# A change to a kernel

A Trainium2 kernel in Tile. Each change is traced through the code before it is run; then its result is given, and at the end why.

## The inputs

From the reference program:

~~~python
D_MODEL = 1024
BATCH = 1
SEQ = 512
DEPTH = 2
CHUNK = 64
SGU_GROUPS = 4
SGU_GROUP_DIM = 64
SGU_WIDTH = SGU_GROUPS * SGU_GROUP_DIM
SGU_BLOCK = 128
RET_HEADS = 4
RET_KDIM = 64
RET_VDIM = 64
POOL_WINDOWS = (2, 4, 8, 16)
POOL_GROUP_DIM = 64
POOL_WIDTH = 4 * POOL_GROUP_DIM
MLA_HEADS = 4
MLA_Q_RANK = 256
MLA_KV_RANK = 128
MLA_NOPE_DIM = 64
MLA_ROPE_DIM = 32
MLA_V_DIM = 64
Q_BLOCK = 128
ROPE_BASE = 10000.0
N_BRANCH = 4
BRANCH_WIDTH = 256
D_FF = 2816
PLE_DIM = 256
ALPHA = (2 * DEPTH) ** 0.25
BETA = (8 * DEPTH) ** -0.25
LN_EPS = 1e-5
RMS_EPS = 1e-6
GN_EPS = 1e-5
IN_SIZES = (SGU_WIDTH, SGU_WIDTH,
            RET_HEADS * RET_KDIM, RET_HEADS * RET_KDIM, RET_HEADS * RET_VDIM, RET_HEADS * RET_VDIM,
            POOL_WIDTH,
            MLA_Q_RANK, MLA_KV_RANK, MLA_ROPE_DIM,
            N_BRANCH * D_MODEL)
IN_COLS = sum(IN_SIZES)
kernel_name = 'hybrid_gated_streaming_block'
~~~

The reference program's inputs, by name, type and shape:

~~~text
x: float32 [1, 512, 1024]
p: float32 [2, 1, 512, 256]
positions: int32 [1, 512]
ffn1_up: float32 [2, 1024, 5632]
ffn1_down: float32 [2, 2816, 1024]
ln1_g: float32 [2, 1024]
ln1_b: float32 [2, 1024]
w_in: float32 [2, 1024, 6304]
sgu_ln_g: float32 [2, 256]
sgu_ln_b: float32 [2, 256]
sgu_w: float32 [2, 4, 128, 128]
sgu_b: float32 [2, 4, 128]
pool_w: float32 [2, 4, 64, 64]
pool_scale: float32 [2, 256]
mla_q_norm: float32 [2, 256]
mla_kv_norm: float32 [2, 128]
mla_w_uq: float32 [2, 256, 384]
mla_w_ukv: float32 [2, 128, 512]
w_branch: float32 [2, 4, 256, 1024]
w_out: float32 [2, 1024, 1024]
ln2_g: float32 [2, 1024]
ln2_b: float32 [2, 1024]
ffn2_up: float32 [2, 1024, 5632]
ffn2_down: float32 [2, 2816, 1024]
w_ple_gate: float32 [2, 1024, 1024]
w_ple: float32 [2, 256, 1024]
ln3_g: float32 [2, 1024]
ln3_b: float32 [2, 1024]
~~~

## The kernel

This version passes the check below.

~~~python
import math
from contextlib import ExitStack
import numpy as np
import concourse.bass as bass
import concourse.tile as tile
from concourse import mybir
F32 = mybir.dt.float32
F32R = mybir.dt.float32r
I32 = mybir.dt.int32
AF = mybir.ActivationFunctionType
ALU = mybir.AluOpType
AX = mybir.AxisListType
PSUM = bass.MemoryType.PSUM
DRAM = bass.MemoryType.DRAM
P = 128
D = 1024
KD = D // P
T2 = 7
LATE = 4
SEQ = 512
NT = SEQ // P
DEPTH = 2
NFF = 22
ALPHA2 = 2.0 * float(np.float32((2 * DEPTH) ** 0.25))
CHUNKS = ((0, 10), (10, 22))
GELU_C = math.sqrt(2.0 / math.pi)
QSCALE = float(np.float32(96.0 ** -0.5))
class Chain:
    def __init__(self, gen):
        self.gen, self.ready, self.done = gen, 0.0, False
class Weave:
    def __init__(self):
        self.now, self.chains, self.depth = 0.0, [], 0
    def tick(self, us):
        self.now += us
        if self.depth == 0:
            for c in list(self.chains):
                if not c.done and c.ready <= self.now:
                    self.step(c)
    def step(self, c):
        self.depth += 1
        try:
            wait = next(c.gen)
            c.ready = self.now + wait
        except StopIteration:
            c.done = True
            self.chains.remove(c)
        self.depth -= 1
    def spawn(self, gen):
        c = Chain(gen)
        self.chains.append(c)
        self.step(c)
        return c
    def need(self, *cs):
        for c in cs:
            while not c.done:
                self.now = max(self.now, c.ready)
                self.step(c)
class Trunk:
    def __init__(self, tc, ctx, t):
        self.tc, self.nc, self.t = tc, tc.nc, t
        pool = lambda *a, **k: ctx.enter_context(tc.tile_pool(*a, **k))
        self.const = pool(name="const", bufs=1)
        self.ring = pool(name="ring", bufs=1)
        self.small = pool(name="small", bufs=4)
        self.dram = pool(name="dram", bufs=1, space=DRAM)
        self.psum = pool(name="psum", bufs=8, space=PSUM)
        c = self.const
        self.xh = c.tile([P, KD, SEQ], F32R, tag="xh", name="xh")
        self.xl = c.tile([P, KD, SEQ], F32R, tag="xl", name="xl")
        self.ident = c.tile([P, P], F32, tag="ident", name="ident")
        self.mhalf = c.tile([P, 8], F32, tag="mhalf", name="mhalf")
        self.st, self.ln = {}, []
        self.scratch = [self.dram.tile([P, D], F32, tag=f"xs{i}", name=f"xs{i}") for i in range(NT)]
        self.w = Weave()
    def bank(self, name, shape=None):
        return self.psum.tile(shape or [P, 512], F32, tag="b", name=name)
    def weights(self, src, n=1024):
        s = self.ring.tile([P, 1024], F32, tag="stage", name="stage", bufs=3)
        h = self.ring.tile([P, 1024], F32R, tag="whi", name="whi", bufs=6)
        lo = self.ring.tile([P, 1024], F32R, tag="wlo", name="wlo", bufs=6)
        self.nc.sync.dma_start(out=s[:, :n], in_=src)
        self.split(h[:, :n], lo[:, :n], s[:, :n])
        return h, lo
    def mm3(self, ps, lh, ll, rh, rl, start, stop):
        mm = self.nc.tensor.matmul
        mm(ps, lh, rl, start=start, stop=False)
        mm(ps, ll, rh, start=False, stop=False)
        mm(ps, lh, rh, start=False, stop=stop)
        self.w.tick(3 * max(ps.free_size() / 2370.0, 0.105))
    def mm(self, ps, l, r, start, stop):
        self.nc.tensor.matmul(ps, l, r, start=start, stop=stop)
        self.w.tick(max(ps.free_size() / 597.0, 0.212))
    def transpose(self, ps, src):
        self.nc.tensor.transpose(ps, src, self.ident)
        self.w.tick(0.107)
    def split(self, hi, lo, src):
        self.nc.scalar.copy(hi, src)
        self.nc.vector.tensor_tensor(lo, src, hi.bitcast(F32), op=ALU.subtract)
    def load(self, out, in_):
        self.nc.sync.dma_start(out=out, in_=in_)
    def rstd(self, var, eps, n, name):
        nc = self.nc
        r = self.small.tile([P, n], F32, tag="rs" + name, name="rs" + name)
        nc.vector.tensor_scalar(r, var, eps, None, op0=ALU.add)
        nc.gpsimd.tensor_tensor(r, r, self.mhalf[:, :n], op=ALU.pow)
        return r
    def begin(self, up, fp):
        ws = [[self.ring.tile([P, 1024], F32R, tag=q, name=q, bufs=6) for q in ("whi", "wlo")] for _ in range(4)]
        raw = [fp.tile([P, 1024], F32, tag="h", name=f"w0_{q}", bufs=12) for q in range(4)]
        ps = [self.bank("up") for _ in range(4)]
        for kk in range(KD // 2):
            ks, c = slice(2 * kk, 2 * kk + 2), slice(256 * kk, 256 * kk + 256)
            x = fp.tile([P, 2, SEQ], F32, tag="h", name=f"x0_{kk}", bufs=12)
            def weight(q):
                self.nc.sync.dma_start(out=raw[q][:, c], in_=up[q // 2, q % 2][:, c])
                self.split(ws[q][0][:, c], ws[q][1][:, c], raw[q][:, c])
            weight(0)
            for j in range(2):
                self.nc.sync.dma_start(out=x[:, j, :], in_=self.t["xT"][:, 2 * kk + j, :])
                self.split(self.xh[:, 2 * kk + j, :], self.xl[:, 2 * kk + j, :], x[:, j, :])
            for q in range(1, 4):
                weight(q)
        for kk in range(KD // 2):
            for w, p in zip(ws, ps):
                for k in (2 * kk, 2 * kk + 1):
                    c = slice(k * P, (k + 1) * P)
                    self.mm3(p, w[0][:, c], w[1][:, c], self.xh[:, k, :], self.xl[:, k, :], k == 0, k == KD - 1)
        return ps
    def constants(self):
        self.load(self.ident, self.t["ident"])
        self.nc.gpsimd.memset(self.mhalf, -0.5)
        self.trig()
    def trig(self):
        nc, t, c = self.nc, self.t, self.const
        NF = 48
        self.cos = c.tile([P, NT, NF], F32, tag="cos", name="cos")
        self.sin = c.tile([P, NT, NF], F32, tag="sin", name="sin")
        two_pi = 2.0 * math.pi
        def parts(v):
            out = []
            for _ in range(2):
                m, e = math.frexp(v)
                q = math.floor(m * 4096) / 4096 * 2.0 ** e
                out.append(q)
                v -= q
            return out + [v]
        A, B = two_pi * 2048, two_pi
        a1, a2, a3 = parts(A)
        b1, b2, b3 = parts(B)
        magic = 12582912.0
        v = nc.vector
        with self.tc.tile_pool(name="trig", bufs=1) as tp:
            pi = tp.tile([P, NT], I32, tag="pi", name="pi")
            nc.sync.dma_start(out=pi, in_=t["pos"])
            fr = tp.tile([P, NF], F32, tag="fr", name="fr")
            nc.sync.dma_start(out=fr, in_=t["freq"].partition_broadcast(P))
            pf = tp.tile([P, NT], F32, tag="pf", name="pf")
            v.tensor_copy(pf, pi)
            mk = lambda n: tp.tile([P, NT, NF], F32, tag=n, name=n)
            r, k, s, e = mk("r"), mk("k"), mk("s"), mk("e")
            v.tensor_tensor(r, pf.unsqueeze(2).to_broadcast([P, NT, NF]),
                            fr.unsqueeze(1).to_broadcast([P, NT, NF]), op=ALU.mult)
            def rnd(src, scale):
                v.tensor_scalar(k, src, scale, magic, op0=ALU.mult, op1=ALU.add)
                v.tensor_scalar(k, k, -magic, None, op0=ALU.add)
            rnd(r, 1.0 / A)
            v.scalar_tensor_tensor(r, k, -a1, r, op0=ALU.mult, op1=ALU.add)
            v.scalar_tensor_tensor(r, k, -a2, r, op0=ALU.mult, op1=ALU.add)
            v.tensor_scalar(e, k, a3, None, op0=ALU.mult)
            v.tensor_tensor(s, r, e, op=ALU.subtract)
            rnd(s, 1.0 / B)
            v.scalar_tensor_tensor(r, k, -b1, r, op0=ALU.mult, op1=ALU.add)
            v.scalar_tensor_tensor(r, k, -b2, r, op0=ALU.mult, op1=ALU.add)
            v.tensor_tensor(r, r, e, op=ALU.subtract)
            v.scalar_tensor_tensor(r, k, -b3, r, op0=ALU.mult, op1=ALU.add)
            lim = 3.1415925
            v.tensor_scalar(r, r, -lim, lim, op0=ALU.max, op1=ALU.min)
            nc.scalar.activation(self.sin, r, AF.Sin)
            nc.scalar.activation(s, r, AF.Sin, scale=0.5)
            v.tensor_tensor(s, s, s, op=ALU.mult)
            v.tensor_scalar(self.cos, s, -2.0, 1.0, op0=ALU.mult, op1=ALU.add)
    def load_res(self, z, src):
        for i in range(NT):
            self.load(z[i], src[i])
    def load_gb(self, g, b, l, which):
        self.load(g, self.t[f"ln{which}_g"][l].partition_broadcast(P))
        self.load(b, self.t[f"ln{which}_b"][l].partition_broadcast(P))
    def stats(self, z, i, half):
        if half == 0:
            self.st[i] = self.small.tile([P, 2, 6], F32, tag="st", name="st", bufs=5)
        self.nc.vector.bn_stats(self.st[i][:, half, :], z[:, half * 512:(half + 1) * 512])
    def norm(self, z, i, g, b, last):
        nc = self.nc
        mv = self.small.tile([P, 2], F32, tag="mv", name="mv")
        nc.vector.bn_aggr(mv, self.st[i])
        r = self.rstd(mv[:, 1:2], 4e-5, 1, "ln")
        cols = [slice(j * 512, (j + 1) * 512) for j in range(2)]
        for c in cols:
            nc.vector.scalar_tensor_tensor(z[:, c], z[:, c], mv[:, 0:1], g[:, c], op0=ALU.subtract, op1=ALU.mult)
        for j, c in enumerate(cols):
            nc.vector.scalar_tensor_tensor(z[:, c], z[:, c], r[:, 0:1], b[:, c], op0=ALU.mult, op1=ALU.add)
            if last:
                nc.sync.dma_start(out=self.t["out"][i][:, c], in_=z[:, c])
        if last:
            return
        self.load(self.scratch[i], z)
        for j in range(2):
            yield 8.5 if j == 0 else 1.0
            ps = self.bank("lnT", [P, 4, P])
            for q in range(4):
                k = 4 * j + q
                self.transpose(ps[:, q, :], z[:, k * P:(k + 1) * P])
            sl = (slice(None), slice(4 * j, 4 * j + 4), slice(i * P, (i + 1) * P))
            self.split(self.xh[sl], self.xl[sl], ps)
    def ready(self, *toks):
        if self.ln:
            self.w.need(*(self.ln[i] for i in toks))
    def up_mm(self, ps, w, c0, c1):
        for k in range(KD):
            s = slice(k * P, (k + 1) * P)
            self.mm3(ps[:, c0:c1], w[0][:, s], w[1][:, s], self.xh[:, k, c0:c1], self.xl[:, k, c0:c1],
                     k == 0, k == KD - 1)
    def ffn(self, l, which, res, last):
        nc, t = self.nc, self.t
        up, dn = t[f"up{which}"][l], t[f"dn{which}"][l]
        with ExitStack() as ctx:
            if which == 2:
                pp = ctx.enter_context(self.tc.tile_pool(name=f"ple{l}", bufs=1, reuse_waits="tile"))
                pt = self.load_p(l, pp)
            fp = ctx.enter_context(self.tc.tile_pool(name=f"ffn{l}{which}", bufs=1, reuse_waits="tile"))
            z = [fp.tile([P, D], F32, tag=f"z{i}", name=f"z{i}") for i in range(NT)]
            g, b = [fp.tile([P, D], F32, tag=q, name=q) for q in ("lng", "lnb")]
            def load_rows():
                self.load_res(z, res)
                self.load_gb(g, b, l, 1 if which == 1 else 3)
            if l or which == 2:
                load_rows()
            if which == 2:
                self.ple(l, z, pp, pt)
            lead = 2 if which == 1 else 0
            alpha = ALPHA2 if which == 1 else None
            h = {}
            def finish(tt, pa, pb):
                sa = fp.tile([P, SEQ], F32, tag="sa", name="sa", bufs=2)
                hm = fp.tile([P, SEQ], F32, tag="hm", name="hm", bufs=2)
                ht = fp.tile([P, 2, SEQ], F32R, tag="h", name="h", bufs=12)
                nc.scalar.activation(sa, pa, AF.Silu)
                nc.vector.tensor_tensor(hm, sa, pb, op=ALU.mult)
                self.split(ht[:, 0, :], ht[:, 1, :], hm)
                h[tt] = ht
            def accumulate(i, half, ps):
                zs = z[i][:, half * 512:(half + 1) * 512]
                if alpha is not None and first:
                    nc.vector.scalar_tensor_tensor(zs, zs, alpha, ps, op0=ALU.mult, op1=ALU.add)
                else:
                    nc.vector.tensor_tensor(zs, zs, ps, op=ALU.add)
                if tail:
                    self.stats(z[i], i, half)
            for ci, (k0, k1) in enumerate(CHUNKS):
                first, tail = ci == 0, ci == len(CHUNKS) - 1
                tt = k0
                if first and lead:
                    if l == 0:
                        ps = self.begin(up, fp)
                        self.constants()
                        load_rows()
                    else:
                        ws = [self.weights(up[q // 2, q % 2]) for q in range(4)]
                        ps = [self.bank("up") for _ in range(4)]
                        for c0 in (0, 256):
                            self.ready(c0 // P, c0 // P + 1)
                            for w, p in zip(ws, ps):
                                self.up_mm(p, w, c0, c0 + 256)
                    for q in range(lead):
                        finish(q, ps[2 * q], ps[2 * q + 1])
                    tt = lead
                while tt < k1:
                    ps = []
                    for ab in range(2):
                        w = self.weights(up[tt, ab])
                        p = self.bank("up")
                        self.up_mm(p, w, 0, SEQ)
                        ps.append(p)
                    finish(tt, *ps)
                    tt += 1
                for half in range(2):
                    ps = [self.bank(f"dn{i}") for i in range(NT)]
                    pairs = list(range(k0 // 2, k1 // 2))
                    late = pairs[-LATE:] if tail and half else []
                    def mm(pr, w, i):
                        for j in range(2):
                            k = 2 * pr + j
                            s, m = slice(i * P, (i + 1) * P), slice(j * 512, (j + 1) * 512)
                            self.mm3(ps[i], h[k][:, 0, s], h[k][:, 1, s], w[0][:, m], w[1][:, m],
                                     k == k0, k == k1 - 1)
                    for pr in pairs:
                        if pr in late:
                            continue
                        w = self.weights(dn[pr, half])
                        for i in range(NT):
                            mm(pr, w, i)
                    if late:
                        ws = [self.weights(dn[pr, half]) for pr in late]
                        self.ln = []
                        for i in range(NT):
                            for pr, w in zip(late, ws):
                                mm(pr, w, i)
                            accumulate(i, half, ps[i])
                            self.ln.append(self.w.spawn(self.norm(z[i], i, g, b, last)))
                    else:
                        for i in range(NT):
                            accumulate(i, half, ps[i])
    def load_p(self, l, pp):
        ps_ = pp.tile([P, 2, SEQ], F32, tag="ps", name="ps_")
        ph = pp.tile([P, 2, SEQ], F32R, tag="ph", name="ph")
        pl = pp.tile([P, 2, SEQ], F32R, tag="pl", name="pl")
        self.load(ps_, self.t["pT"][l])
        self.split(ph, pl, ps_)
        return ph, pl
    def ple(self, l, z, pp, pt):
        nc, t = self.nc, self.t
        ph, pl = pt
        for half in range(2):
            wp = self.weights(t["wple"][l, half])
            pws = []
            for i in range(NT):
                s = slice(i * P, (i + 1) * P)
                pw = self.bank("pw")
                for k in range(2):
                    m = slice(k * 512, (k + 1) * 512)
                    self.mm3(pw, ph[:, k, s], pl[:, k, s], wp[0][:, m], wp[1][:, m], k == 0, k == 1)
                pws.append(pw)
            for i, pg in self.tok_proj("pg", t["wpg"][l, :, half], 512):
                tg = pp.tile([P, 512], F32, tag="tg", name="tg", bufs=2)
                nc.scalar.activation(tg, pg, AF.Tanh, scale=0.5)
                nc.vector.scalar_tensor_tensor(tg, tg, 1.0, pws[i], op0=ALU.add, op1=ALU.mult)
                zs = z[i][:, half * 512:(half + 1) * 512]
                nc.vector.scalar_tensor_tensor(zs, zs, ALPHA2, tg, op0=ALU.mult, op1=ALU.add)
    def tok_proj(self, name, src, n):
        ws = [self.weights(src[pr], 2 * n) for pr in range(4)]
        for i in range(NT):
            self.ready(i)
            s = slice(i * P, (i + 1) * P)
            ps = self.bank(name)
            for k in range(KD):
                w, m = ws[k // 2], slice((k % 2) * n, (k % 2 + 1) * n)
                self.mm3(ps[:, :n], self.xh[:, k, s], self.xl[:, k, s], w[0][:, m], w[1][:, m],
                         k == 0, k == KD - 1)
            yield i, ps
    def rope(self, o, x, i, half, col, pool, nh):
        c = self.cos[:, i, col:col + half].unsqueeze(1).to_broadcast([P, nh, half])
        s = self.sin[:, i, col:col + half].unsqueeze(1).to_broadcast([P, nh, half])
        tt = pool.tile([P, 2, nh, half], F32, tag="t2", name="rt", bufs=T2)
        t1, t2 = tt[:, 0], tt[:, 1]
        x1, x2, o1, o2 = x[:, :, :half], x[:, :, half:], o[:, :, :half], o[:, :, half:]
        v = self.nc.vector
        v.tensor_tensor(t1, x2, s, op=ALU.mult)
        v.tensor_tensor(t2, x1, s, op=ALU.mult)
        v.tensor_tensor(o1, x1, c, op=ALU.mult)
        v.tensor_tensor(o2, x2, c, op=ALU.mult)
        v.tensor_tensor(o1, o1, t1, op=ALU.subtract)
        v.tensor_tensor(o2, o2, t2, op=ALU.add)
    def to_feature(self, y, src, i):
        ps = self.bank("yT", [P, 2, P])
        for k in range(2):
            self.transpose(ps[:, k, :], src[:, k * P:(k + 1) * P])
        sl = (slice(None), slice(0, 2), slice(i * P, (i + 1) * P))
        self.split(y[0][sl], y[1][sl], ps)
    def mix(self, l, res):
        nc, t, tc = self.nc, self.t, self.tc
        spawn, need = self.w.spawn, self.w.need
        with tc.tile_pool(name=f"mixo{l}", bufs=1, reuse_waits="tile") as op:
            def pair(b):
                return [op.tile([P, 2, SEQ], F32R, tag=f"y{j}", name=f"y{b}{j}", bufs=3) for j in range(2)]
            accs = {}
            def branch(b, y, final=None):
                for f in range(KD):
                    if f % 4 == 0:
                        wb = self.weights(t["wbr"][l, b, f // 4])
                    w = self.weights(t["wg"][l, f, b])
                    ps = self.bank("gate")
                    self.up_mm(ps, w, 0, SEQ)
                    tg = op.tile([P, SEQ], F32, tag="gate", name="gate", bufs=3)
                    nc.scalar.activation(tg, ps, AF.Tanh, scale=0.5)
                    ps = self.bank("br")
                    for k in range(2):
                        m = slice((2 * (f % 4) + k) * P, (2 * (f % 4) + k + 1) * P)
                        self.mm3(ps, wb[0][:, m], wb[1][:, m], y[0][:, k, :], y[1][:, k, :], k == 0, k == 1)
                    if f not in accs:
                        accs[f] = op.tile([P, SEQ], F32, tag=f"acc{f}", name=f"acc{f}")
                        nc.vector.scalar_tensor_tensor(accs[f], tg, 1.0, ps, op0=ALU.add, op1=ALU.mult)
                        continue
                    pr = op.tile([P, SEQ], F32, tag="pr", name="pr", bufs=2)
                    nc.vector.scalar_tensor_tensor(pr, tg, 1.0, ps, op0=ALU.add, op1=ALU.mult)
                    nc.vector.tensor_tensor(accs[f], accs[f], pr, op=ALU.add)
                    if final is not None:
                        self.split(final[:, 0, f, :], final[:, 1, f, :], accs[f])
            with tc.tile_pool(name=f"chain{l}", bufs=1, reuse_waits="tile") as cp:
                y0, y2, y1 = pair(0), pair(2), pair(1)
                c0 = self.sgu(l, cp, y0)
                c2 = self.pooling(l, cp, y2)
                c1 = self.retention(l, cp, y1)
                need(*c2)
                branch(2, y2)
                need(c0)
                y3 = pair(3)
                c3 = self.mla(l, cp, y3)
                branch(0, y0)
                need(c1[0])
                need(*c1[1])
                branch(1, y1)
                need(c3[0])
                need(*c3[1])
            with tc.tile_pool(name=f"tail{l}", bufs=1, reuse_waits="tile") as mp:
                mg = mp.tile([P, 2, KD, SEQ], F32R, tag="mg", name="mg")
                z = [mp.tile([P, D], F32, tag=f"z{i}", name=f"z{i}") for i in range(NT)]
                g, b_ = [mp.tile([P, D], F32, tag=q, name=q) for q in ("lng", "lnb")]
                self.load_res(z, res)
                self.load_gb(g, b_, l, 2)
                branch(3, y3, mg)
                for half in range(2):
                    ps = [self.bank(f"wo{i}") for i in range(NT)]
                    def mm(pr, w, i):
                        for k in (2 * pr, 2 * pr + 1):
                            s, m = slice(i * P, (i + 1) * P), slice((k % 2) * 512, (k % 2 + 1) * 512)
                            self.mm3(ps[i], mg[:, 0, k, s], mg[:, 1, k, s], w[0][:, m], w[1][:, m],
                                     k == 0, k == KD - 1)
                    def add(i):
                        zs = z[i][:, half * 512:(half + 1) * 512]
                        nc.vector.scalar_tensor_tensor(zs, zs, ALPHA2, ps[i], op0=ALU.mult, op1=ALU.add)
                        self.stats(z[i], i, half)
                    late = [0, 1, 2, 3][-LATE:] if half else []
                    for pr in range(4 - len(late)):
                        w = self.weights(t["wo"][l, pr, half])
                        for i in range(NT):
                            mm(pr, w, i)
                    ws = {pr: self.weights(t["wo"][l, pr, half]) for pr in late}
                    if half:
                        self.ln = []
                    for i in range(NT):
                        for pr in late:
                            mm(pr, ws[pr], i)
                        add(i)
                        if half:
                            self.ln.append(spawn(self.norm(z[i], i, g, b_, False)))
    def mla(self, l, cp, y):
        nc, t = self.nc, self.t
        v = nc.vector
        gn = cp.tile([P, 384], F32, tag="gn", name="gn")
        self.load(gn[:, :256], t["mla_q_norm"][l].partition_broadcast(P))
        self.load(gn[:, 256:], t["mla_kv_norm"][l].partition_broadcast(P))
        qT = cp.tile([P, 4, SEQ], F32, tag="big8", name="qT", bufs=3)
        kT = cp.tile([P, 4, SEQ], F32, tag="big8", name="kT", bufs=3)
        kpe = cp.tile([P, NT, 32], F32, tag="kpe", name="kpe")
        vs = cp.tile([P, NT, 4, 64], F32, tag="t4", name="vs", bufs=2)
        def heads(i, ps):
            s = slice(i * P, (i + 1) * P)
            ss = self.small.tile([P, 2], F32, tag="ss", name="ss")
            cn = cp.tile([P, 384], F32, tag="t2", name="cn", bufs=T2)
            nc.scalar.activation(cn[:, :256], ps[:, :256], AF.Square, accum_out=ss[:, 0:1])
            nc.scalar.activation(cn[:, 256:], ps[:, 256:384], AF.Square, accum_out=ss[:, 1:2])
            v.tensor_scalar(ss[:, 0:1], ss[:, 0:1], 1.0 / 256, None, op0=ALU.mult)
            v.tensor_scalar(ss[:, 1:2], ss[:, 1:2], 1.0 / 128, None, op0=ALU.mult)
            r = self.rstd(ss, 1e-6, 2, "rm")
            v.scalar_tensor_tensor(cn[:, :256], ps[:, :256], r[:, 0:1], gn[:, :256], op0=ALU.mult, op1=ALU.mult)
            v.scalar_tensor_tensor(cn[:, 256:], ps[:, 256:384], r[:, 1:2], gn[:, 256:], op0=ALU.mult, op1=ALU.mult)
            self.rope(kpe[:, i:i + 1, :], ps[:, 384:416].unsqueeze(1), i, 16, 32, cp, 1)
            yield 5.5
            pt = self.bank("cT", [P, 3, P])
            for k in range(3):
                self.transpose(pt[:, k, :], cn[:, k * P:(k + 1) * P])
            ch = cp.tile([P, 3, P], F32R, tag="t2", name="ch", bufs=T2)
            cl = cp.tile([P, 3, P], F32R, tag="t2", name="cl", bufs=T2)
            self.split(ch, cl, pt)
            if not up:
                up.extend((self.weights(t["w_uq"][l], 768), self.weights(t["w_ukv"][l], 512)))
            wq, wkv = up
            yield 2.5
            pq = self.bank("pq", [P, 4, 96])
            for k in range(2):
                m = slice(384 * k, 384 * k + 384)
                self.mm3(pq.rearrange("p h d -> p (h d)"), ch[:, k, :], cl[:, k, :], wq[0][:, m], wq[1][:, m],
                         k == 0, k == 1)
            qs = cp.tile([P, 4, 96], F32, tag="t2", name="qs", bufs=T2)
            nc.scalar.copy(qs[:, :, :64], pq[:, :, :64])
            self.rope(qs[:, :, 64:], pq[:, :, 64:], i, 16, 32, cp, 4)
            pk = self.bank("pk", [P, 4, P])
            self.mm3(pk.rearrange("p h d -> p (h d)"), ch[:, 2, :], cl[:, 2, :], wkv[0][:, :512], wkv[1][:, :512],
                     True, True)
            ks = cp.tile([P, 4, 96], F32, tag="t2", name="ks", bufs=T2)
            nc.scalar.copy(ks[:, :, :64], pk[:, :, :64])
            nc.gpsimd.tensor_copy(ks[:, :, 64:], kpe[:, i, :].unsqueeze(1).to_broadcast([P, 4, 32]))
            v.tensor_copy(vs[:, i], pk[:, :, 64:])
            yield 3.0
            for src, dst, sc in ((qs, qT, QSCALE), (ks, kT, 1.0)):
                pt = self.bank("qkT", [P, 4, P])
                for h in range(4):
                    self.transpose(pt[:96, h, :], src[:, h, :])
                nc.scalar.activation(dst[:96, :, s], pt[:96], AF.Copy, scale=sc)
        def finish(i, pv, sm):
            v.reciprocal(sm, sm)
            yt = cp.tile([P, 4, 64], F32, tag="t2", name="yt", bufs=T2)
            v.tensor_tensor(yt, pv, sm.unsqueeze(2).to_broadcast([P, 4, 64]), op=ALU.mult)
            yield 1.5
            self.to_feature(y, yt.rearrange("p h e -> p (h e)"), i)
        def attend(ready):
            yield 3.0
            a, bq = [], []
            items = [(i, h) for i in range(NT) for h in range(4)]
            state = {}
            for step in range(len(items) + 2):
                if step < len(items):
                    i, h = items[step]
                    n = (i + 1) * P
                    self.w.need(*ready[:i + 1])
                    sc = self.bank("sc")
                    self.mm(sc[:, :n], qT[:96, h, i * P:n], kT[:96, h, :n], True, True)
                    if h == 0:
                        state[i] = (self.small.tile([P, 4], F32, tag="sm", name="sm"), self.bank("pv", [P, 4, 64]))
                    sm = state[i][0]
                    v.memset(sc[0:64, n - 64:n], -1e30)
                    mx = self.small.tile([P, 1], F32, tag="mx", name="mx")
                    v.tensor_reduce(mx, sc[:, :n], axis=AX.X, op=ALU.max, negate=True)
                    pr = cp.tile([P, SEQ], F32, tag="t2", name="pr", bufs=T2)
                    nc.scalar.activation(pr[:, :n], sc[:, :n], AF.Exp, bias=mx, accum_out=sm[:, h:h + 1])
                    a.append((i, h, pr))
                if bq:
                    i, h, pT = bq.pop(0)
                    sm, pv = state[i]
                    for j in range(i + 1):
                        self.mm(pv[:, h, :], pT[:, j * P:(j + 1) * P], vs[:, j, h, :], j == 0, j == i)
                    if h == 3:
                        fin.append(self.w.spawn(finish(i, pv, sm)))
                if step >= 1 and step <= len(items):
                    i, h, pr = a.pop(0)
                    n = (i + 1) * P
                    pt = self.bank("prT")
                    for j in range(i + 1):
                        self.transpose(pt[:, j * P:(j + 1) * P], pr[:, j * P:(j + 1) * P])
                    pT = cp.tile([P, SEQ], F32, tag="t2", name="pT", bufs=T2)
                    v.tensor_copy(pT[:, :n], pt[:, :n])
                    bq.append((i, h, pT))
                yield 3.0
        fin = []
        up = []
        ready = [self.w.spawn(heads(i, ps)) for i, ps in self.tok_proj("mlap", t["wm"][l], 416)]
        return self.w.spawn(attend(ready)), fin
    def retention(self, l, cp, y):
        nc, t = self.nc, self.t
        v = nc.vector
        dec = cp.tile([P, 4, P], F32, tag="dec", name="dec")
        dk = cp.tile([P, 3, 4], F32, tag="dk", name="dk")
        st = [cp.tile([P, 2, P], F32, tag=f"state{i}", name=f"state{i}") for i in range(3)]
        kz = cp.tile([P, 4, SEQ], F32, tag="big8", name="kz", bufs=3)
        qf = cp.tile([P, 2, SEQ], F32, tag="t4", name="qf", bufs=2)
        ke = cp.tile([P, 3, 256], F32, tag="ke", name="ke")
        self.load(dec, t["decay"])
        self.load(dk, t["decay_row"])
        nc.gpsimd.memset(kz[64:, 0:4:2, :], 0.0)
        nc.gpsimd.memset(kz[:64, 1:4:2, :], 0.0)
        for q in st:
            nc.gpsimd.memset(q[:64, :, 64:], 0.0)
            nc.gpsimd.memset(q[64:, :, :64], 0.0)
        def per_head(j, i):
            return dk[:, j, :].unsqueeze(2).to_broadcast([P, 4, 64])
        def heads(i, ps):
            s = slice(i * P, (i + 1) * P)
            qk = cp.tile([P, 8, 64], F32, tag="t2", name="qk", bufs=T2)
            self.rope(qk, ps.rearrange("p (h d) -> p h d", d=64), i, 32, 0, cp, 8)
            if i < 3:
                v.tensor_tensor(ke[:, i, :].rearrange("p (h d) -> p h d", d=64), qk[:, 4:, :], per_head(0, i), op=ALU.mult)
            yield 4.0
            pt = self.bank("rT", [P, 4, P])
            for k in range(4):
                self.transpose(pt[:, k, :], qk[:, 2 * k:2 * k + 2, :].rearrange("p h d -> p (h d)"))
            nc.scalar.copy(qf[:, :, s], pt[:, 0:2, :])
            nc.scalar.copy(kz[:64, 0:4:2, s], pt[:64, 2:4, :])
            nc.scalar.copy(kz[64:, 1:4:2, s], pt[64:, 2:4, :])
        ready = [self.w.spawn(heads(i, ps)) for i, ps in self.tok_proj("rqk", t["wqk"][l], 512)]
        vg = cp.tile([P, NT, 512], F32, tag="big8", name="vg", bufs=3)
        for i, ps in self.tok_proj("rvg", t["wvg"][l], 512):
            nc.scalar.copy(vg[:, i, :256], ps[:, :256])
            nc.scalar.activation(vg[:, i, 256:], ps[:, 256:], AF.Silu)
        def finish(i, o, far):
            yt = cp.tile([P, 4, 64], F32, tag="t2", name="yt", bufs=T2)
            if far is not None:
                v.tensor_tensor(yt, far, per_head(1, i), op=ALU.mult)
                v.tensor_tensor(yt, yt, o, op=ALU.add)
                o = yt
            sb = self.small.tile([P, 4, 6], F32, tag="gst", name="gst")
            mv = self.small.tile([P, 4, 2], F32, tag="gmv", name="gmv")
            for h in range(4):
                v.bn_stats(sb[:, h, :], o[:, h, :])
                v.bn_aggr(mv[:, h, :], sb[:, h, :])
            r = self.rstd(mv[:, :, 1], 1e-5, 4, "gn")
            v.tensor_tensor(yt, o, mv[:, :, 0:1].to_broadcast([P, 4, 64]), op=ALU.subtract)
            v.tensor_tensor(yt, yt, r.unsqueeze(2).to_broadcast([P, 4, 64]), op=ALU.mult)
            v.tensor_tensor(yt, yt, vg[:, i, 256:].rearrange("p (h e) -> p h e", e=64), op=ALU.mult)
            yield 6.0
            self.to_feature(y, yt.rearrange("p h e -> p (h e)"), i)
        def attend():
            yield 2.0
            for i in range(NT):
                s = slice(i * P, (i + 1) * P)
                self.w.need(ready[i])
                sc = self.bank("rs", [P, 4, P])
                for h in range(4):
                    self.mm(sc[:, h, :], kz[:, h, s], qf[:, h // 2, s], True, True)
                sd = cp.tile([P, 4, P], F32, tag="t2", name="sd", bufs=T2)
                v.tensor_tensor(sd, sc, dec, op=ALU.mult)
                far = None
                if i:
                    far = self.bank("rf", [P, 4, 64])
                    for pr in range(2):
                        self.mm(far[:, 2 * pr:2 * pr + 2, :], qf[:, pr, s], st[i - 1][:, pr, :], True, True)
                if i < 3:
                    kv = self.bank("rkv", [P, 2, P])
                    for pr in range(2):
                        c = slice(pr * P, (pr + 1) * P)
                        self.mm(kv[:, pr, :], ke[:, i, c], vg[:, i, c], True, True)
                    for pr in range(2):
                        for e in range(2):
                            c = slice(64 * e, 64 * e + 64)
                            if i:
                                v.scalar_tensor_tensor(st[i][c, pr, c], st[i - 1][c, pr, c], dk[c, 2, pr:pr + 1],
                                                       kv[c, pr, c], op0=ALU.mult, op1=ALU.add)
                            else:
                                v.tensor_copy(st[i][c, pr, c], kv[c, pr, c])
                yield 3.0
                o = self.bank("ro", [P, 4, 64])
                for h in range(4):
                    self.mm(o[:, h, :], sd[:, h, :], vg[:, i, h * 64:(h + 1) * 64], True, True)
                fin.append(self.w.spawn(finish(i, o, far)))
                yield 1.0
        fin = []
        return self.w.spawn(attend()), fin
    def sgu(self, l, cp, y):
        nc, t = self.nc, self.t
        v = nc.vector
        wT = cp.tile([P, 4, P], F32, tag="swT", name="swT")
        gb = cp.tile([P, 2, 256], F32, tag="sgb", name="sgb")
        bs = cp.tile([P, 4], F32, tag="sbs", name="sbs")
        self.load(wT, t["sgu_wT"][l])
        nc.gpsimd.affine_select(wT, wT, pattern=[[0, 4], [1, P]], base=0, channel_multiplier=-1,
                                compare_op=ALU.is_ge, fill=0.0)
        self.load(gb[:, 0, :], t["sgu_ln_g"][l].partition_broadcast(P))
        self.load(gb[:, 1, :], t["sgu_ln_b"][l].partition_broadcast(P))
        self.load(bs, t["sgu_bT"][l])
        uv = cp.tile([P, NT, 512], F32, tag="big8", name="uv", bufs=3)
        for i, ps in self.tok_proj("suv", t["wuv"][l], 512):
            xh = cp.tile([P, 512], F32, tag="t2", name="sxh", bufs=T2)
            sq = cp.tile([P, 512], F32, tag="t2", name="ssq", bufs=T2)
            nc.scalar.activation(xh, ps, AF.Copy, scale=0.5)
            nc.scalar.activation(sq, ps, AF.Square)
            v.tensor_scalar(sq, sq, 0.044715, 1.0, op0=ALU.mult, op1=ALU.add)
            v.tensor_tensor(sq, sq, xh, op=ALU.mult)
            nc.scalar.activation(sq, sq, AF.Tanh, scale=2.0 * GELU_C)
            v.scalar_tensor_tensor(uv[:, i, :], sq, 1.0, xh, op0=ALU.add, op1=ALU.mult)
            st = self.small.tile([P, 6], F32, tag="sst", name="sst")
            mv = self.small.tile([P, 2], F32, tag="smv", name="smv")
            vv = uv[:, i, 256:]
            v.bn_stats(st, vv)
            v.bn_aggr(mv, st)
            r = self.rstd(mv[:, 1:2], 1e-5, 1, "sg")
            v.scalar_tensor_tensor(vv, vv, mv[:, 0:1], gb[:, 0, :], op0=ALU.subtract, op1=ALU.mult)
            v.scalar_tensor_tensor(vv, vv, r[:, 0:1], gb[:, 1, :], op0=ALU.mult, op1=ALU.add)
        def mixing():
            yield 14.0
            ys = cp.tile([P, NT, 256], F32, tag="t4", name="ys", bufs=2)
            for g in range(4):
                ps = self.bank("smx", [P, NT, 64])
                self.mm(ps, wT[:, g, :], uv[:, :, 256 + g * 64:256 + (g + 1) * 64], True, True)
                v.scalar_tensor_tensor(ys[:, :, g * 64:(g + 1) * 64], ps, bs[:, g:g + 1],
                                       uv[:, :, g * 64:(g + 1) * 64], op0=ALU.add, op1=ALU.mult)
            yield 6.0
            for i in range(NT):
                self.to_feature(y, ys[:, i, :], i)
                yield 1.0
        return self.w.spawn(mixing())
    def pooling(self, l, cp, y):
        nc, t = self.nc, self.t
        v = nc.vector
        wp = cp.tile([P, 2, P], F32, tag="pw", name="pw")
        nc.gpsimd.memset(wp, 0.0)
        for gi in range(4):
            q = slice((gi % 2) * 64, (gi % 2 + 1) * 64)
            self.load(wp[q, gi // 2, q], t["pool_w"][l, gi])
        psc = cp.tile([P, 2], F32, tag="psc", name="psc")
        inv = cp.tile([P, 2, 17], F32, tag="pinv", name="pinv")
        self.load(psc, t["pool_sT"][l])
        self.load(inv, t["pool_inv"])
        def windows(m, ps):
            z = cp.tile([P, 16 + SEQ], F32, tag="t2", name="pz", bufs=T2)
            s1 = cp.tile([P, 16 + SEQ], F32, tag="t2", name="ps1", bufs=T2)
            s2 = cp.tile([P, 16 + SEQ], F32, tag="t2", name="ps2", bufs=T2)
            for q in (z, s1, s2):
                nc.gpsimd.memset(q[:, :16], 0.0)
            nc.scalar.copy(z[:, 16:], ps)
            cur, nxt, sh = z, s1, 1
            for step in range(1 + 2 * m):
                v.tensor_tensor(nxt[:, 16:], cur[:, 16:], cur[:, 16 - sh:16 - sh + SEQ], op=ALU.add)
                cur, nxt, sh = nxt, (s2 if nxt is s1 else s1), sh * 2
            v.tensor_tensor(nxt[64:, 16:], cur[64:, 16:], cur[64:, 16 - sh:16 - sh + SEQ], op=ALU.add)
            v.tensor_copy(nxt[:64, 16:], cur[:64, 16:])
            pl = cp.tile([P, SEQ], F32, tag="t2", name="ppl", bufs=T2)
            v.scalar_tensor_tensor(pl, nxt[:, 16:], inv[:, m, 16:17], z[:, 16:], op0=ALU.mult, op1=ALU.subtract)
            v.tensor_tensor(pl[:, :16], nxt[:, 16:32], inv[:, m, :16], op=ALU.mult)
            v.tensor_tensor(pl[:, :16], pl[:, :16], z[:, 16:32], op=ALU.subtract)
            yield 13.0
            po = self.bank("ppo")
            self.mm(po, wp[:, m, :], pl, True, True)
            hi, lo = y[0][:, m, :], y[1][:, m, :]
            nc.scalar.activation(hi, po, AF.Copy, scale=psc[:, m:m + 1])
            v.scalar_tensor_tensor(lo, po, psc[:, m:m + 1], hi.bitcast(F32), op0=ALU.mult, op1=ALU.subtract)
        cs = []
        for m in range(2):
            w = self.weights(t["wp"][l, m])
            ps = self.bank("pp")
            self.ready(*range(NT))
            self.up_mm(ps, w, 0, SEQ)
            cs.append(self.w.spawn(windows(m, ps)))
        return cs
    def run(self):
        res = [self.t["x"][i] for i in range(NT)]
        with self.tc.manual_schedule(engines={mybir.EngineType.PE}):
            for l in range(DEPTH):
                self.ffn(l, 1, res, False)
                res = self.scratch
                self.mix(l, res)
                self.ffn(l, 2, res, l == DEPTH - 1)
def trunk(tc, t):
    with ExitStack() as ctx:
        Trunk(tc, ctx, t).run()
def shape_constants():
    freq = np.concatenate([
        (10000.0 ** (-(np.arange(0, d, 2, dtype=np.float32) / np.float32(d)).astype(np.float64))).astype(np.float32)
        for d in (64, 32)])
    gamma = 1.0 - 2.0 ** (-5.0 - np.arange(4))
    j, i = np.arange(P)[:, None], np.arange(P)[None, :]
    allowed = (j // 64) <= (i // 64)
    decay = np.where(allowed[:, None, :], gamma[None, :, None] ** np.abs(i - j)[:, None, :] * 0.125, 0.0)
    row = np.zeros((P, 3, 4))
    row[:, 0] = gamma[None] ** (127 - j) * 0.125
    row[:, 1] = gamma[None] ** (j + 1)
    row[:, 2, :2] = gamma[2 * np.arange(2)[None] + j // 64] ** 128
    inv = np.zeros((P, 2, 17), np.float32)
    for m in range(2):
        for half in range(2):
            w = (2, 4, 8, 16)[2 * m + half]
            inv[half * 64:(half + 1) * 64, m] = 1.0 / np.minimum(np.arange(17) + 1, w)
    return {"ident": np.eye(P, dtype=np.float32), "freq": freq, "decay": decay.astype(np.float32),
            "decay_row": row.astype(np.float32), "pool_inv": inv}
def layout(a):
    a = {k: np.asarray(v) for k, v in a.items()}
    L = DEPTH
    o = {}
    x = a["x"].reshape(SEQ, D)
    o["x"] = x.reshape(NT, P, D)
    o["xT"] = x.reshape(SEQ, KD, P).transpose(2, 1, 0)
    o["pT"] = a["p"].reshape(L, SEQ, 2, P).transpose(0, 3, 2, 1)
    o["pos"] = a["positions"].reshape(NT, P).T
    def stat(w, nm):
        lead, nk = w.shape[:-2], w.shape[-2] // P
        n = len(lead)
        w = w.reshape(*lead, nk, P, nm, P)
        w = w.transpose(*range(n), n + 2, n + 1, n, n + 3)
        return w.reshape(*lead, nm, P, nk * P)
    def mov(w, n):
        k, m = w.shape[-2], w.shape[-1]
        w = w.reshape(L, k // (2 * P), 2, P, m // n, n)
        return w.transpose(0, 1, 4, 3, 2, 5).reshape(L, k // (2 * P), m // n, P, 2 * n)
    for q in (1, 2):
        w = stat(a[f"ffn{q}_up"], 44)
        o[f"up{q}"] = w.reshape(L, 2, NFF, P, D).transpose(0, 2, 1, 3, 4)
        o[f"dn{q}"] = mov(a[f"ffn{q}_down"], 512)
    w = a["w_in"]
    o["wuv"] = mov(w[:, :, 0:512], 512)[:, :, 0]
    o["wqk"] = mov(w[:, :, 512:1024], 512)[:, :, 0]
    o["wvg"] = mov(w[:, :, 1024:1536], 512)[:, :, 0]
    o["wp"] = stat(w[:, :, 1536:1792], 2)
    o["wm"] = mov(w[:, :, 1792:2208], 416)[:, :, 0]
    o["wg"] = stat(w[:, :, 2208:], 32).reshape(L, 4, KD, P, D).transpose(0, 2, 1, 3, 4)
    o["wbr"] = (stat(a["w_branch"], KD).reshape(L, 4, 2, 4, P, 256).transpose(0, 1, 2, 4, 3, 5)
                .reshape(L, 4, 2, P, D))
    o["wo"] = mov(a["w_out"], 512)
    o["wpg"] = mov(a["w_ple_gate"], 512)
    o["wple"] = mov(a["w_ple"], 512)[:, 0]
    o["w_uq"] = a["mla_w_uq"].reshape(L, 2, P, 384).transpose(0, 2, 1, 3).reshape(L, P, 768)
    o["w_ukv"] = a["mla_w_ukv"]
    o["sgu_wT"] = a["sgu_w"].transpose(0, 3, 1, 2)
    o["sgu_bT"] = a["sgu_b"].transpose(0, 2, 1)
    o["pool_w"] = a["pool_w"]
    o["pool_sT"] = a["pool_scale"].reshape(L, 2, P).transpose(0, 2, 1)
    for k in ("ln1_g", "ln1_b", "ln2_g", "ln2_b", "ln3_g", "ln3_b", "mla_q_norm", "mla_kv_norm",
              "sgu_ln_g", "sgu_ln_b"):
        o[k] = a[k]
    o.update(shape_constants())
    return {k: np.ascontiguousarray(v) for k, v in o.items()}
def kernel(**inputs):
    import concourse.bacc as bacc
    from concourse.bass_utils import run_bass_kernel_spmd
    arrays = layout(inputs)
    nc = bacc.Bacc("TRN2", target_bir_lowering=False, num_devices=1)
    t = {k: nc.dram_tensor(k + "_in", v.shape, mybir.dt.from_np(v.dtype), kind="ExternalInput").ap()
         for k, v in arrays.items()}
    t["out"] = nc.dram_tensor("out", (NT, P, D), F32, kind="ExternalOutput").ap()
    with tile.TileContext(nc) as tc:
        trunk(tc, t)
    r = run_bass_kernel_spmd(nc, [{k + "_in": v for k, v in arrays.items()}], core_ids=[0])
    return np.asarray(r.results[0]["out"]).reshape(1, SEQ, D)
~~~

## The check

Each version is built for the chip and then run in the instruction-level simulator with its race detector on. The run must end, and the outputs must be finite and agree with the reference within bounds. A version can fail by a data race, a semaphore race, a deadlock, NaN or inf, wrong values, a read of memory that it has not written, or a refusal by the build. The simulator fills memory that was never written with NaN and refuses most reads of bytes that still belong to an earlier tile. Tile gives a tile its slot at its first write; tiles of one tag take their slots in the order in which the code first writes them, while other ready work may be reordered; a deadlock over slots is found when the kernel is built.

## Change 1, to the kernel above

~~~diff
--- before.py
+++ after.py
@@ -17,6 +17,7 @@
 KD = D // P
 T2 = 7
 LATE = 4
+SLACK = 1.5
 SEQ = 512
 NT = SEQ // P
 DEPTH = 2
@@ -41,7 +42,7 @@
         self.depth += 1
         try:
             wait = next(c.gen)
-            c.ready = self.now + wait
+            c.ready = self.now + wait * SLACK
         except StopIteration:
             c.done = True
             self.chains.remove(c)
@@ -109,8 +110,12 @@
         ws = [[self.ring.tile([P, 1024], F32R, tag=q, name=q, bufs=6) for q in ("whi", "wlo")] for _ in range(4)]
         raw = [fp.tile([P, 1024], F32, tag="h", name=f"w0_{q}", bufs=12) for q in range(4)]
         ps = [self.bank("up") for _ in range(4)]
+        warm = fp.tile([P, SEQ], F32R, tag="h", name="warm", bufs=12)
+        self.nc.vector.memset(warm, 0.0)
+        for _ in range(12):
+            self.nc.tensor.matmul(ps[3], warm[:, :P], warm, start=True, stop=True)
         for kk in range(KD // 2):
-            ks, c = slice(2 * kk, 2 * kk + 2), slice(256 * kk, 256 * kk + 256)
+            c = slice(256 * kk, 256 * kk + 256)
             x = fp.tile([P, 2, SEQ], F32, tag="h", name=f"x0_{kk}", bufs=12)
             def weight(q):
                 self.nc.sync.dma_start(out=raw[q][:, c], in_=up[q // 2, q % 2][:, c])
@@ -263,8 +268,6 @@
                 if first and lead:
                     if l == 0:
                         ps = self.begin(up, fp)
-                        self.constants()
-                        load_rows()
                     else:
                         ws = [self.weights(up[q // 2, q % 2]) for q in range(4)]
                         ps = [self.bank("up") for _ in range(4)]
@@ -276,6 +279,9 @@
                         finish(q, ps[2 * q], ps[2 * q + 1])
                     tt = lead
                 while tt < k1:
+                    if l == 0 and which == 1 and tt == lead + 2:
+                        self.constants()
+                        load_rows()
                     ps = []
                     for ab in range(2):
                         w = self.weights(up[tt, ab])
~~~

### Trace

1. Diff in order.
 - `SLACK = 1.5` scales each chain's `c.ready`, which moves where chains emit PE work; this touches tags `t2`, `t4`, `big8`, `y0`/`y1`, `whi`/`wlo` and the banks.
 - `begin` adds `warm` [128,512] F32R in tag `h`, a VectorE memset, and 12 matmuls into `ps[3]`; the unused `ks` goes.
 - `constants()` and `load_rows()` move from after `begin` to the loop trip `tt == lead + 2`.

2. `warm` and slots. Tag `h` has 12 slots of 4 KiB; `warm` needs 2 KiB. `begin` now holds 4 raw + 1 warm + 4 x = 9. Chunk 0 then makes ten `ht`: three take fresh slots, and the other seven reuse slots whose last readers (warm matmuls, splits) were emitted earlier. Nothing waits forward.

3. `warm` operands. The stationary `warm[:, :P]` is [128,128] and the moving operand [128,512], so the output is 512 fp32, one bank. The memset writes all 512 columns first. Is a zero memset into float32r accepted? The passing code already writes F32R tiles from VectorE in `split`, but memsets only F32 tiles. Zero needs no rounding, and the Trainium skill does not say whether memset takes this dtype. This remains a builder uncertainty.

4. Does warm-up pollute `ps[3]`? Every warm matmul has `start=True`. The real group's first matmul also has `start=True`, and the Trainium skill's PSUM page says such a matmul clears the bits and overwrites. Matmuls complete in program order, and 0·0 is finite. `ps[3]` takes its bank before `ps[0]`; only four of eight are used. Closed.

5. Moved constants. `lead` is 2, so `tt` runs 2,3,4 and fires at 4, once; chunk 1 runs 10–21. First users: `z` in chunk 0's `accumulate`, after tt=9; `mhalf` and `g`/`b` in `norm`; `ident` in its transposes; `cos` in retention. All follow the writes. `trig` (about 3 KiB) sits above `sa`/`hm` (8 KiB); const 32, ring 60 and fp 80 KiB leave ample room.

6. SLACK and pooling/retention. The `t2` tag has 7 slots; a cycle can close if a PE reader of a new tile is ahead of the PE reader that frees its slot. One 512-column projection ticks about 5.2. With `windows(0)` spawned at 0, `pl0` is read at 19.5. `qk0`, `qk1` arrive near 10.4, 15.6. Under strict rotation `qk1` needs `pl0`'s slot; its transposes come at 21.6, after 19.5. For `pl1`, read at 24.7, the seventh later tile is `qk3` at about 31. Neither closes a cycle.

7. SLACK and MLA heads. Delays become 8.25, 3.75, 4.5; tokens come 4.2 apart plus nested matmuls. Near 17 the live set is `ch1, cl1, qs0, ks0, cn3, ch2, cl2`: exactly 7. Head 1 then reads `ch1`/`cl1` before allocating `qs1`. Near 23 it is `qs1, ks1, pr, qs2, ks2, ch3, cl3`: 7 again, freed by head 1's transposes near 26. Under rotation the tightest is `pr` on `cn3`'s slot: `cn3` is read near 23, `pr` transposed near 30.5. The reads are ordered.

8. Other tags.
 - `kT` reuses `big8`, needing retention's last `kz` reads: `attend` lasts about 27 plus matmuls, while `branch(2)` ticks about 52 before `mla`.
 - `vs` needs `ys` or `qf`, both finished by then.
 - `y3`: `y2` is written first (19.5 against about 26 for `y0`), and its reads end in `branch(2)`.
 - `whi`: `wq` is last read near 28; by rotation its slot is wanted at `branch(0)` f=3, after about 34.

9. Norms. The delay grows to 12.75, but `ready(i)` forces each chain before its columns of `xh` are read, and the `scratch` store is emitted before the first yield. In `ple`, overlaid `z` may wait for norm 3; four `pw` banks plus one or two `pg` leave room for `lnT`, and `tg` with two buffers only stalls VectorE. Closed.

10. Weighing. No numerical path changes and no slot cycle was found. The riskiest access is the PE read of `pr` in `cn3`'s slot, closed by head 3's `self.transpose(pt[:, k, :], cn[...])` being emitted earlier. The open risks are the builder's view of the F32R memset and the clock estimates of step 7. The forecast is a pass.

Verdict before the run: it passes the check (chance of passing: 69 in 100).

### Result

The version was refused by the build.

~~~text
AssertionError: memset: ap has dtype dt.float32r, which MEMSET cannot write (the compiler back end fails NEFF generation with NCC_IXCG864, an ISA check); memset a float32 bitcast of the access pattern instead, ap.bitcast(dt.float32), which fills it with the constant's float32 bits (a float32r matmul truncates the low 12 mantissa bits of whatever the tile holds)
  line 740, in trunk: Trunk(tc, ctx, t).run()
  line 734, in run: self.ffn(l, 1, res, False)
  line 270, in ffn: ps = self.begin(up, fp)
  line 114, in begin: self.nc.vector.memset(warm, 0.0)
~~~

## Trying a fix

Step 3 left this open: the message settles that MEMSET cannot write dt.float32r, the dtype of `warm`, at line 114 of `begin`. The repair can write the same zero bytes through a float32 view, as the message puts it; every other memset already targets an F32 tile.

~~~diff
--- before.py
+++ after.py
@@ -112,5 +112,5 @@
         ps = [self.bank("up") for _ in range(4)]
         warm = fp.tile([P, SEQ], F32R, tag="h", name="warm", bufs=12)
-        self.nc.vector.memset(warm, 0.0)
+        self.nc.vector.memset(warm.bitcast(F32), 0.0)
         for _ in range(12):
             self.nc.tensor.matmul(ps[3], warm[:, :P], warm, start=True, stop=True)
~~~

The memset now writes 512 float32 zeros per partition into the same bytes, and zero survives the float32r truncation. `warm` stays F32R for the twelve matmuls, and `split` already calls `bitcast(F32)` on whole tiles such as `ph`. No slot or bank is added. The main risk is a fault hidden behind the refusal: `SLACK` keeps `t2` tiles alive longer in the MLA heads, where seven slots fill up. A pass is likelier than not. Chance of passing: 75 in 100.

The patched version passed the check.

The run confirms that the one-line patch is enough for the check: `SLACK = 1.5`, the twelve warm matmuls and the moved constants all pass with it. The hidden fault that the forecast feared did not appear. The patch cures the fault for the check and gives up no overlap and no part of the change; it was not run on a chip.

## Why change 1 failed

The deciding rule concerns the operand's dtype, not the constant: MEMSET has no float32r output, and the refusal, raised while the kernel is built, is its source here. Before the change every memset wrote an F32 tile or bank, and the F32R tiles were written only by copies, activations and VectorE arithmetic, so no line met the rule.

On a chip. The build refuses this version, so no program exists and nothing reaches a chip.

The trace in hindsight. Step 3 found the place but argued from the value: "Zero needs no rounding". That `split` writes F32R tiles showed only that a copy and a subtract may write them. The printed kernel held the hint: its memsets, on `mhalf`, `kz`, `q`, `wp` and `sc`, write F32, and `hi.bitcast(F32)` shows the idiom. That pattern does not prove the rule, but the new memset was the odd one out, so step 10 should have ranked it first.

Step 5 puts `const` at 32 KiB, which is `xh` and `xl` alone; `ident`, `cos` and `sin` add about 2 KiB, and the room is still ample.

Step 6 counts `t2` tiles in the order of the `tile()` calls. `rope` writes `rt` before `qk`, and a slot goes at the first write, so under strict rotation the second token's `rt` takes `pl0`'s slot and the fourth token's takes `pl1`'s, not `qk1` and `qk3`; the order of reads it compares is unchanged.

Step 7 says that head 1 "reads `ch1`/`cl1` before allocating `qs1`". In the code the copy into `qs` comes before the `pk` matmul, the last reader of `ch` and `cl`. No cycle follows, because that matmul does not read `qs`: it can run and free the slots that `qs1` waits for. Step 7 also leaves `rope`'s short-lived `rt` tiles out of its two live sets. Steps 7 and 10 pair `pr` with `cn3`'s slot, but by the ticks in the code one tick steps heads 2 and 3 before `attend`, so the seventh tile first written after `cn3` is `qs2`, not `pr`; the transposes of `cn3` still come before any PE read of either.

Step 9 says `tg` "only stalls VectorE", but `tg` is first written by `nc.scalar.activation`, so a wait for its slot holds ScalarE.

The patched version keeps `SLACK = 1.5` and passes, so the conclusion of steps 6 to 8, that no slot cycle closes, holds for this schedule; the clock estimates themselves were not measured.

To carry over. When a change adds a memset, check the dtype of the access pattern that it writes: the builder refuses float32r for MEMSET whatever the value, even where copies and tensor_tensor write such tiles, and accepts a `bitcast(F32)` view of the same tile.
